# A change to a kernel

A Trainium2 kernel in Tile. Each change is traced through the code before it is run; then its result is given, and at the end why.

## The inputs

From the reference program:

~~~python
D_MODEL = 1024
BATCH = 1
SEQ = 256
DEPTH = 1
A_HEADS = 8
A_HEAD_DIM = 128
IDX_HEADS = 8
IDX_DIM = 64
TOPK_MAX = 256
Q_BLOCK = 128
REL_BUCKETS = 32
REL_MAX_DIST = 128
B_HEADS = 8
B_HEAD_DIM = D_MODEL // B_HEADS
B_CHUNK = 64
C_HEADS = 4
C_QK_DIM = 256
C_V_DIM = 512
C_CHUNK = 128
N_GROUPS = 4
EXPERTS_PER_GROUP = 8
N_EXPERTS = N_GROUPS * EXPERTS_PER_GROUP
EXPERT_TOPK = 2
D_EXPERT = 512
EPS = 1e-6
A_WIDTH = A_HEADS * A_HEAD_DIM
B_WIDTH = B_HEADS * B_HEAD_DIM
C_QK_WIDTH = C_HEADS * C_QK_DIM
C_V_WIDTH = C_HEADS * C_V_DIM
IN_SPLITS = (A_WIDTH, A_WIDTH, A_WIDTH, IDX_HEADS * IDX_DIM, IDX_DIM, IDX_HEADS,
             B_WIDTH, B_WIDTH, B_WIDTH, B_WIDTH,
             C_QK_WIDTH, C_QK_WIDTH, C_V_WIDTH, C_V_WIDTH,
             D_MODEL, D_MODEL, D_MODEL)
N_IN = sum(IN_SPLITS)
DEPTH_2 = 2
N_A = DEPTH_2 // 2
N_B = DEPTH_2 - N_A
D_FF = ((8 * D_MODEL // 3 + 127) // 128) * 128
FFN_RES_SCALE = 0.5
D_A = 2 * D_MODEL
CHUNK = 128
SGU_GROUPS = 8
def setup_inputs(seed=0):
    out = dict(first_inputs(seed))
    for name, value in second_inputs(seed + 1).items():
        if name != "x":
            out[name + "_2"] = value
    return out
def setup_inputs(seed=0):
    import zlib
    import numpy as np
    out = dict(_drawn_inputs(seed))
    spreads = {}
    factors = {'norm2_g': 2.765,
     'hgrn_norm_g': 4.145,
     'router_group_b': 64.0,
     'router_expert_b': 8.0,
     'ffn_norm_2': 3.866,
     'mix_norm_2': 3.916,
     'a_ln_g_2': 33.074,
     'a_ln_b_2': 32.238,
     'a_b_s_2': 4.81,
     'kv_norm_2': 20.349,
     'final_norm_2': 8.328}
    for name, (base, spread) in spreads.items():
        noise = np.random.default_rng([zlib.crc32(name.encode()), seed]).standard_normal(out[name].shape)
        drawn = base * np.exp(spread * noise) if base else spread * noise
        out[name] = jnp.asarray(drawn.astype(out[name].dtype))
    for name, factor in factors.items():
        out[name] = (out[name] * factor).astype(out[name].dtype)
    return out
~~~

## The kernel

This version passes the check below. Parts that the changes do not touch are left out, as marked.

~~~python
import numpy as np
from contextlib import ExitStack, contextmanager
import concourse.bass as bass
import concourse.tile as tile
from concourse import mybir
from concourse.bass import ds
F32 = mybir.dt.float32
F32R = mybir.dt.float32r
I32 = mybir.dt.int32
U8 = mybir.dt.uint8
AF = mybir.ActivationFunctionType
OP = mybir.AluOpType
AX = mybir.AxisListType
PSUM = bass.MemoryType.PSUM
DRAM = bass.MemoryType.DRAM
D = 1024
S = 256
KT = D // 128
NEG = -1.0e38
REPL = -3.4e38
EPS = 1e-6
NE = 32
DE = 512
CAP = 64
DFF = 2816
NF = DFF // 128
AH = 8
BH = 8
CH = 4
NB8 = 9
WS, WSX, WHL, WHX = 3, 5, 3, 2
ADA_EVERY, ADA_FROM = 3, 6
SECOND = 1, 3
FRONT = 4
XG = 11
TCK = dict(schedule_with_timeline_sim=True)
def pack_b(w):
    k, n = w.shape
    return w.reshape(k // 128, 128, n // 256, 256).transpose(2, 1, 0, 3).reshape(n // 256, 128, -1)
def pack_a(w):
    k, n = w.shape
    return w.reshape(k // 512, 4, 128, n // 512, 512).transpose(3, 0, 2, 1, 4).reshape(-1, 128, 2048)
def pack_o(w):
    k = w.shape[0]
    return w.reshape(k // 256, 2, 128, 1024).transpose(0, 2, 1, 3).reshape(k // 256, 128, 2048)
def col(v):
    return v.reshape(-1, 128).T
# ... lines 48 to 50 left out
    ident = np.eye(128, dtype=np.float32)
# ... lines 52 to 90 left out
CONST_M = ["before", "i2", "iota"]
CONST_G = ["upto"]
CONST_S = ["strict"]
def cat_consts(names, cs):
    return np.ascontiguousarray(np.concatenate([cs[n] for n in names], 1))
# ... lines 96 to 154 left out
class Program:
    def __init__(self, tc, d, out, dbg=None, cap_limit=CAP):
# ... lines 157 to 161 left out
        self.res = self.edge = None
# ... lines 163 to 168 left out
    def dbg(self, name, ap):
        if name in self.dbgs:
            if self.res is not None:
                for t in range(2):
                    self.res(t)
                self.res = None
            self.nc.sync.dma_start(self.dbgs[name], ap)
    def stage(self, ap, n=2048):
        if self.ahead:
            return self.ahead.pop(0)
        i = self.nws
        self.nws += 1
        if self.wsx is not None and i % (WS + self.nx[0]) >= WS:
            ws = self.wsx.tile([128, 2048], F32, name="wsx", bufs=self.nx[0])
        else:
            ws = self.stg.tile([128, 2048], F32, name="ws", bufs=WS)
        self.nc.sync.dma_start(ws[:, :n], ap)
        return ws
    def load_ahead(self, aps):
        self.ahead = [self.stage(ap) for ap in aps]
    def weights(self, ap, kt, n=2048):
        nc = self.nc
        ws = self.stage(ap, n)
        m, per, w = n // 2, kt // 2, n // kt
        behind = self.behind
        if self.nfront < FRONT:
            behind = self.fronts.get(min(self.nfront, 2) - 1)
            self.nfront += 1
        parts = []
        for i in range(2):
            if self.wsx is not None and self.nhalf % (WHL + self.nx[1]) >= WHL:
                wh = self.wsx.tile([128, 1024], F32R, name="whx", bufs=self.nx[1])
                wl = self.wsx.tile([128, 1024], F32R, name="wlx", bufs=self.nx[1])
            else:
                wh = self.stg.tile([128, 1024], F32R, name="wh", bufs=WHL)
                wl = self.stg.tile([128, 1024], F32R, name="wl", bufs=WHL)
            src = ws[:, i * m:i * m + m]
            self.nhalf += 1
            w1 = nc.scalar.copy(wh[:, :m], src)
            w2 = nc.vector.tensor_sub(wl[:, :m], src, wh[:, :m].bitcast(F32))
            if behind:
                self.no_sync(w1, behind[0])
                self.no_sync(w2, behind[1])
            parts.append((wh, wl))
        self.nunit += 1
        if self.jobs and self.nunit >= ADA_FROM and self.nunit % ADA_EVERY == 0:
            self.jobs.pop(0)()
        next(self.steps, None)
        def get(k, c0=0, c1=w):
            o = (k % per) * w
            return tuple(p[:, o + c0:o + c1] for p in parts[k // per])
        return get
    def mm3(self, out, lh, ll, rh, rl, start, stop):
        mm = self.nc.tensor.matmul
        mm(out, ll, rh, start=start, stop=False)
        mm(out, lh, rl, start=False, stop=False)
        mm(out, lh, rh, start=False, stop=stop)
    def unit_b(self, ap, hi, lo, kt=KT, n=2):
        w = self.weights(ap, kt)
        ps = self.psum.tile([128, n, S], F32, name="mm", tag="mm", bufs=4)
        for j in range(n):
            for k in range(kt):
                self.mm3(ps[:, j], *w(k, j * 128, j * 128 + 128), hi[:, k], lo[:, k], k == 0, k == kt - 1)
        return ps
    def mms(self, n=1, tag="mm"):
        ps = [self.psum.tile([128, 512], F32, name=tag, tag=tag, bufs=4) for _ in range(n)]
        return ps if n > 1 else ps[0]
    def block_a(self, aps, hi, lo, mid=None, between=None):
        ps = self.mms(2)
        last = 4 * len(aps) - 1
        for i, ap in enumerate(aps):
            w = self.weights(ap, 4)
            for t in range(2):
# ... lines 242 to 245 left out
                if i == 0 and t == 0 and between is not None:
                    between()
            if i == 0 and mid is not None:
                mid()
        return ps
    def acc4(self):
        return [[self.psum.tile([128, 512], F32, name="bg", tag="bg", bufs=4) for _ in range(2)] for _ in range(2)]
    def unit_o(self, acc, ap, pairs, first, last, mid=None):
        w = self.weights(ap, 2)
        if last:
            order = [(k, t, h) for t in range(2) for h in range(2) for k in range(2)]
        else:
            order = [(k, t, h) for k in range(2) for t in range(2) for h in range(2)]
        for i, (k, t, h) in enumerate(order):
            ts = slice(t * 128, t * 128 + 128)
            self.mm3(acc[t][h], pairs[k][0][:, ts], pairs[k][1][:, ts], *w(k, h * 512, h * 512 + 512), first and k == 0, last and k == 1)
            if i == 3 and mid is not None:
                mid()
    def split(self, hi, lo, src):
        self.nc.scalar.copy(hi, src)
        self.nc.vector.tensor_sub(lo, src, hi.bitcast(F32))
    def evac(self, out, src, scale=None):
        self.flip ^= 1
        if self.flip:
            if scale is None:
                self.nc.scalar.copy(out, src)
            else:
                self.nc.scalar.activation(out, src, AF.Copy, scale=scale)
        else:
            if scale is None:
                self.nc.vector.tensor_copy(out, src)
            else:
                self.nc.vector.tensor_scalar(out, src, scale, None, op0=OP.mult)
    def rms(self, junk, name="rs"):
        nc = self.nc
        ss = self.small.tile([128, 2], F32, name="ss", bufs=2)
        rs = self.small.tile([128, 2], F32, name=name, bufs=2)
        for t in range(2):
            ins = nc.scalar.activation(junk, self.x[:, t], AF.Square, accum_out=ss[:, t:t + 1])
            if self.edge:
                self.chain(self.edge[1], ins)
        self.edge = None
        nc.vector.tensor_scalar(ss, ss, 1.0 / D, EPS, op0=OP.mult, op1=OP.add)
        nc.gpsimd.tensor_tensor(out=rs, in0=ss, in1=self.mhalf[:, :2], op=OP.pow)
        return rs
    def xt_split(self, specs):
        nc = self.nc
        def tile_of(t):
            ts = slice(t * 128, t * 128 + 128)
            if self.res is not None:
                self.res(t)
            if t:
                self.res = None
            elif self.edge:
                self.fronts, self.nfront = {}, 0
            pss = self.mms(2)
            for k in range(KT):
                nc.tensor.transpose(pss[k % 2][:, (k // 2) * 128:(k // 2) * 128 + 128],
                                    self.x[:, t, k * 128:k * 128 + 128], self.ident)
            for gain, hi, lo in specs:
                for k in range(KT):
                    src = pss[k % 2][:, (k // 2) * 128:(k // 2) * 128 + 128]
                    h = nc.scalar.activation(hi[:, k, ts], src, AF.Copy, scale=gain[:, k:k + 1])
                    l = nc.vector.scalar_tensor_tensor(lo[:, k, ts], src, gain[:, k:k + 1], hi[:, k, ts].bitcast(F32),
                                                       op0=OP.mult, op1=OP.subtract)
                    if self.edge:
                        self.chain(self.edge[0], l)
                        self.chain(self.edge[1], h)
                        self.fronts[t] = h, l
        return tile_of
    def t_split(self, src, hi, lo, n, gain=None):
        nc = self.nc
        for i in range(0, n, 2):
            ps = self.mms().rearrange("p (a b) -> p a b", a=2)
            for j in range(2):
                for t in range(2):
                    nc.tensor.transpose(ps[:, j, t * 128:t * 128 + 128], src(i + j, t), self.ident)
            c = slice(i, i + 2)
            if gain is None:
                self.split(hi[:, c], lo[:, c], ps)
            else:
                nc.scalar.activation(hi[:, c], ps, AF.Copy, scale=gain)
                nc.vector.scalar_tensor_tensor(lo[:, c], ps, gain, hi[:, c].bitcast(F32), op0=OP.mult, op1=OP.subtract)
    def row(self, pool, ap, n=1024, name="row", **kw):
        r = pool.tile([128, n], F32, name=name, **kw)
        self.nc.sync.dma_start(r, ap.to_broadcast([128, n]))
        return r
    def run(self):
        tc, nc, d = self.tc, self.nc, self.d
        with ExitStack() as es:
            self.main = es.enter_context(tc.tile_pool(name="main", bufs=1))
            self.small = es.enter_context(tc.tile_pool(name="small", bufs=1))
            self.stg = es.enter_context(tc.tile_pool(name="stg", bufs=3))
            self.psum = es.enter_context(tc.tile_pool(name="psum", bufs=4, space=PSUM))
            self.dram = es.enter_context(tc.tile_pool(name="scr", bufs=1, space=DRAM))
            main = self.main
            self.cm = main.tile([128, KT], F32, name="cm")
            nc.sync.dma_start(self.cm, d["c"])
            self.x = main.tile([128, 2, 1024], F32, name="x")
            for t in range(2):
                nc.sync.dma_start(self.x[:, t], d["x"][t * 128:t * 128 + 128])
            k0 = main.tile([128, 256], F32, name="k0")
            nc.sync.dma_start(k0, d["k0"])
            self.ident, self.anti = k0[:, :128], k0[:, 128:]
            self.ones = main.tile([128, 128], F32, name="ones")
            nc.vector.memset(self.ones, 1.0)
            self.mhalf = main.tile([128, 32], F32, name="mhalf")
            nc.vector.memset(self.mhalf, -0.5)
            self.cc = main.tile([128, d["cols"].shape[1]], F32, name="cc")
            nc.sync.dma_start(self.cc, d["cols"])
            self.hi = main.tile([128, KT, S], F32R, name="hi")
            self.lo = main.tile([128, KT, S], F32R, name="lo")
            self.modscr = self.dram.tile([6, 1024], F32, name="modscr")
            self.rowp = es.enter_context(tc.tile_pool(name="rowp", bufs=1))
            self.km = self.rowp.tile([128, 320], F32, name="km")
            with tc.tile_pool(name="mix", bufs=1) as self.mix:
# ... lines 362 to 364 left out
            self.wsx, self.nx = es.enter_context(tc.tile_pool(name="wsx2", bufs=1)), SECOND
            self.ffn(0, fg)
            self.dbg("f0", self.x)
            with tc.tile_pool(name="sgu", bufs=1) as self.sgup:
# ... lines 369 to 371 left out
            self.kvp = es.enter_context(tc.tile_pool(name="kv", bufs=1))
            with tc.tile_pool(name="kvt", bufs=1) as kvt:
                self.ffn(2, between=self.kv(kvt))
            self.dbg("f1", self.x)
            with tc.tile_pool(name="sb", bufs=1) as self.sbp:
# ... lines 377 to 379 left out
            with tc.tile_pool(name="fin", bufs=1) as fin:
                self.last_norm(fin)
    def last_norm(self, fin):
        nc = self.nc
        g = self.row(fin, self.d["rows"][1:2], name="fing")
        junk = fin.tile([128, 512], F32, name="xn")
        for t in range(2):
            self.res(t)
            ss = self.small.tile([128, 2], F32, name="ss", bufs=2)
            rs = self.small.tile([128, 1], F32, name="rsl", bufs=2)
            for h in range(2):
                nc.scalar.activation(junk, self.x[:, t, h * 512:h * 512 + 512], AF.Square, accum_out=ss[:, h:h + 1])
            nc.vector.tensor_scalar(ss[:, 0:1], ss[:, 0:1], 1.0 / D, EPS, op0=OP.mult, op1=OP.add)
            nc.vector.scalar_tensor_tensor(ss[:, 1:2], ss[:, 1:2], 1.0 / D, ss[:, 0:1], op0=OP.mult, op1=OP.add)
            nc.gpsimd.tensor_tensor(out=rs, in0=ss[:, 1:2], in1=self.mhalf[:, :1], op=OP.pow)
            for h in range(2):
                c = slice(h * 512, h * 512 + 512)
                o = fin.tile([128, 512], F32, name="o", bufs=4)
                nc.vector.scalar_tensor_tensor(o, self.x[:, t, c], rs, g[:, c], op0=OP.mult, op1=OP.mult)
                nc.sync.dma_start(self.out[t * 128:t * 128 + 128, c], o)
    def ada_first(self, xt):
        nc = self.nc
        units = {}
        for u in range(4):
            for chunk in (1, 0):
                if u or not chunk:
                    ws = self.b8([128, 2048], name="adaf")
                else:
                    ws = self.mix.tile([128, 2048], F32, name="adw", bufs=1)
# ... lines 409 to 412 left out
        a1 = self.small.tile([128, KT], F32, name="a1")
        sh1 = self.small.tile([128, KT], F32, name="sh1")
        psum, rows = {}, {}
        pe, dve = [], []
        def row(u, chunk, n):
            ws, pr = units[u, chunk], self.mms(tag="bg")
            for k in range(n, KT):
                self.chain(pe, nc.tensor.matmul(pr[:1, :256], self.sc[:, k:k + 1], ws[:, k * 256:k * 256 + 256],
                                                start=(k == n), stop=(k == KT - 1)))
            r = rows[u, chunk] = self.mix.tile([1, 256], F32, name="arow", bufs=2)
            nc.scalar.copy(r, pr[:1, :256])
        def sums(u, chunk, o, acc=None):
            ps, r = self.mms(tag="bg"), rows.get((u, chunk))
            for j in range(2):
                c = slice(j * 128, j * 128 + 128)
                if acc is not None:
                    self.chain(pe, nc.tensor.matmul(ps[:, j:j + 1], acc[:, c], self.ones[:, 0:1], start=True, stop=r is None))
                if r is not None:
                    self.chain(pe, nc.tensor.matmul(ps[:, j:j + 1], r[:, c], self.ones[:1, 0:1], start=acc is None, stop=True))
            c = slice(2 * u, 2 * u + 2)
            self.chain(dve, nc.vector.tensor_add(o[:, c], ps[:, :2], self.cc[:, 8 + 8 * chunk + 2 * u:10 + 8 * chunk + 2 * u]))
        def weigh(u):
            acc = self.small.tile([128, 256], F32, name="acc", bufs=3)
            self.weigh_sum(units[u, 0], acc, 4 if u == 3 else KT, dve)
            return acc
        row(0, 1, 0)
        acc = weigh(0)
        for u in range(4):
# ... lines 441 to 449 left out
            for k in (2 * u, 2 * u + 1):
                h = self.small.tile([128, S], F32, name="hn", tag="tmp", bufs=2)
# ... lines 452 to 456 left out
            for k, h in zip((2 * u, 2 * u + 1), hs):
                self.chain(dve, nc.vector.tensor_sub(self.lo[:, k], h, self.hi[:, k].bitcast(F32)))
    def chain(self, order, ins):
        if order:
            self.no_sync(ins, order[-1])
        order.append(ins)
    def no_sync(self, later, earlier):
        self.tc.add_manual_dep(later.ins, earlier.ins.name,
                               mybir.DependencyInfo(mybir.DependencyClass.NoSync, mybir.DependencyReason.DATA),
                               reason="order")
    def weigh_sum(self, ws, acc, n=KT, order=None):
        for k in range(n):
            w, s = ws[:, k * 256:k * 256 + 256], self.sc[:, k:k + 1]
            if k == 0:
                ins = self.nc.vector.tensor_scalar(acc, w, s, None, op0=OP.mult)
            else:
                ins = self.nc.vector.scalar_tensor_tensor(acc, w, s, acc, op0=OP.mult, op1=OP.add)
            if order is not None:
                self.chain(order, ins)
    def sum_rows(self, acc, o, chunk, u):
        nc = self.nc
        ps = self.mms()
        for j in range(2):
            nc.tensor.matmul(ps[:, j:j + 1], acc[:, j * 128:j * 128 + 128], self.ones[:, 0:1], start=True, stop=True)
        nc.vector.tensor_add(o[:, 2 * u:2 * u + 2], ps[:, :2], self.cc[:, 8 + 8 * chunk + 2 * u:10 + 8 * chunk + 2 * u])
    def ada_jobs(self, chunk, done):
        nc = self.nc
        o = self.small.tile([128, KT], F32, name=f"ada{chunk}")
        accs = {}
        def step(u):
            if u:
                self.sum_rows(accs[u - 1], o, chunk, u - 1)
            if u == 4:
                done(o)
                return
            ws = self.mix.tile([128, 2048], F32, name="adw", bufs=1)
            nc.sync.dma_start(ws, self.d["ada"][chunk * 4 + u])
            accs[u] = self.small.tile([128, 256], F32, name="acc", bufs=3)
            self.weigh_sum(ws, accs[u])
        return [lambda u=u: step(u) for u in range(5)]
    def ada_row(self, chunk, o):
        nc = self.nc
        ps = self.mms()
        nc.tensor.transpose(ps[:KT, :128], o, self.ident)
        r = self.small.tile([KT, 128], F32, name="adar", bufs=1)
        nc.scalar.copy(r, ps[:KT, :128])
        nc.sync.dma_start(self.modscr[chunk:chunk + 1].rearrange("a (n p) -> (a n) p", p=128), r)
    def mod_row(self, pool, chunk, **kw):
        return self.row(pool, self.modscr[chunk:chunk + 1], name=f"row{chunk}", **kw)
    def later_ada(self):
        nc, d = self.nc, self.d
        def scale2(o):
            self.a2c = self.small.tile([128, KT], F32, name="a2c")
            nc.vector.scalar_tensor_tensor(self.a2c, o, 1.0, self.cc[:, 129:137], op0=OP.add, op1=OP.mult)
            self.ada_row(4, self.a2c)
            rw = self.rw = self.mix.tile([128, KT, 36], F32, name="rw")
            nc.sync.dma_start(rw, d["rw"].rearrange("p (k c) -> p k c", k=KT))
            self.rwa = self.rowp.tile([128, KT, 36], F32, name="rwa")
            nc.vector.tensor_mul(self.rwa, rw, self.a2c[:, :, None].to_broadcast([128, KT, 36]))
        def shift2(o):
            self.ada_row(3, o)
            rb = self.small.tile([1, 36], F32, name="rb")
            nc.sync.dma_start(rb, d["rb"])
            ps = self.mms()
            for k in range(KT):
                nc.tensor.matmul(ps[:1, :36], o[:, k:k + 1], self.rw[:, k], start=(k == 0), stop=(k == KT - 1))
            nc.vector.tensor_add(rb, rb, ps[:1, :36])
            ps = self.mms()
            nc.tensor.matmul(ps[:, :36], self.ones[:1], rb, start=True, stop=True)
            self.base = self.small.tile([128, 36], F32, name="rbase")
            nc.vector.tensor_copy(self.base, ps[:, :36])
        def gate1(o):
            self.ada_row(2, o)
            self.gt1 = self.mod_row(self.rowp, 2, tag="row", bufs=2)
        def gate2(o):
            self.ada_row(5, o)
            self.gt2 = self.mod_row(self.rowp, 5, tag="row", bufs=2)
        return self.ada_jobs(4, scale2) + self.ada_jobs(3, shift2) + self.ada_jobs(2, gate1) + self.ada_jobs(5, gate2)
    def b8(self, shape, dt=F32, name="b8"):
        return self.mix.tile(shape, dt, name=name, tag="b8", bufs=NB8)
    def gemm_b(self, off, n, store):
        for u in range(n):
            store(u, self.unit_b(self.d["w_b"][off + u], self.hi, self.lo))
    def hybrid(self):
        nc, d, mix = self.nc, self.d, self.mix
        hi, lo = self.hi, self.lo
        self.sc = self.small.tile([128, KT], F32, name="scm")
# ... lines 544 to 564 left out
        k1 = mix.tile([128, d["k1"].shape[1]], F32, name="k1")
# ... lines 566 to 573 left out
        ik = mix.tile([128, S], F32, name="ik")
        ikw = mix.tile([128, S], F32, name="ikw")
        iw = mix.tile([128, 2, 8], F32, name="iw")
# ... lines 577 to 622 left out
        at = self.retention_scores(cqr, ckr)
        self.branch(32, obs, 4, mg, False)
        ocs = self.retention(at, cv, oc)
        self.branch(36, ocs, 8, mg, False, nk=4)
        self.dbg("mg", mg)
        while self.jobs:
            self.jobs.pop(0)()
        nc.sync.dma_start(self.km, d["km"])
        mh, ml = self.b8([128, KT, S], F32R, name="mh"), self.b8([128, KT, S], F32R, name="ml")
        self.t_split(lambda c, t: mg[:, t, c * 128:c * 128 + 128], mh, ml, KT)
        acc = self.acc4()
        for u in range(4):
            self.unit_o(acc, d["w_out"][u], [(mh[:, 2 * u + j], ml[:, 2 * u + j]) for j in range(2)], u == 0, u == 3)
        for t in range(2):
            for h in range(2):
                c = slice(h * 512, h * 512 + 512)
                tmp = self.small.tile([128, 512], F32, name="tmp", bufs=2)
                nc.vector.tensor_mul(tmp, acc[t][h], self.gt1[:, c])
                nc.vector.tensor_add(self.x[:, t, c], self.x[:, t, c], tmp)
        self.dbg("x1", self.x)
    def proj_a(self, off, nb, store):
        for b in range(nb):
            ps = self.block_a([self.d["w_a"][off + 2 * b], self.d["w_a"][off + 2 * b + 1]], self.hi, self.lo)
            for t in range(2):
                store(t, b, ps[t])
    def silu_to(self, out, ps):
        s = self.small.tile([128, 512], F32, name="tmp", bufs=2)
        self.nc.scalar.activation(s, ps, AF.Sigmoid)
        self.nc.vector.tensor_mul(out, ps, s)
    def branch(self, goff, o, woff, mg, first, nk=2):
        nc, d = self.nc, self.d
        sg = self.b8([128, 2, 1024], name="sg")
# ... lines 655 to 664 left out
    def bias_table(self):
        nc, d = self.nc, self.d
        rel = self.small.tile([32, AH], F32, name="rel")
        nc.sync.dma_start(rel, d["rel"])
        ps = self.psum.tile([128, 512], F32, name="bg", tag="bg", bufs=4)
        nc.tensor.matmul(ps[:AH, :384], rel, self.kk["bucket"][:32], start=True, stop=True)
        g = self.small.tile([AH, 384], F32, name="relg", tag="tmp", bufs=2)
        nc.scalar.copy(g, ps[:AH, :384])
        scr = self.dram.tile([AH, 384], F32, name="relscr")
# ... lines 674 to 677 left out
        for h2 in range(AH // 2):
            ps = self.psum.tile([128, 2, S], F32, name="bg", tag="bg", bufs=4)
            nc.tensor.matmul(ps, self.anti, rev[:, 2 * h2:2 * h2 + 2], start=True, stop=True)
            self.evac(self.bias[:, 2 * h2:2 * h2 + 2], ps)
    def select(self, t, iq, ik, iw):
        nc, mix = self.nc, self.mix
        cneg = self.kk["cneg"]
        W = 128 * (t + 1)
        ts = slice(t * 128, t * 128 + 128)
        sc = mix.tile([128, S], F32, name="score", bufs=2)
        for hp in range(2):
# ... lines 689 to 693 left out
            for j in range(2):
                rl = mix.tile([128, 2, S], F32, name="relu", bufs=2)
# ... lines 696 to 706 left out
        for r in range(8):
            m8 = self.small.tile([128, 8], F32, name="m8", bufs=2)
# ... lines 709 to 713 left out
    def softmax(self, t, sc, aq, ak):
        nc = self.nc
        W = 128 * (t + 1)
        ts = slice(t * 128, t * 128 + 128)
# ... lines 718 to 726 left out
        mx = self.small.tile([128, AH], F32, name="mx", bufs=2)
        sm = self.small.tile([128, AH], F32, name="sm", bufs=2)
# ... lines 729 to 735 left out
    def attend(self, pr, av, oa):
        nc, mix = self.nc, self.mix
        for h2 in range(4):
            po = self.mms(tag="bg").rearrange("p (a b) -> p a b", a=2)
            for j in range(2):
# ... lines 741 to 745 left out
                pt = mix.tile([128, 384], F32, name="pt", bufs=2)
# ... lines 747 to 753 left out
    def gated_decay(self, f, q):
        nc, mix = self.nc, self.mix
        raw = self.cc[:, 120:128]
        mxl = self.small.tile([128, KT], F32, name="lbm")
        lbs = self.small.tile([128, KT], F32, name="lbs")
        lbe = self.small.tile([128, KT], F32, name="lbe")
# ... lines 760 to 765 left out
        lb = self.small.tile([128, KT], F32, name="lb")
        om = self.small.tile([128, KT], F32, name="lbo")
# ... lines 768 to 777 left out
        lev = self.mix.tile([128, 576], U8, name="lev")
# ... lines 779 to 786 left out
            def later(a):
                return a if i == 0 else a.rearrange("p h (b z c) -> p h b z c", z=2, c=c)[:, :, :, 1]
            def heads(a):
                return a if i == 0 else a.rearrange("p h (b c) -> p h b c", c=c)
# ... lines 791 to 808 left out
        for i in range(7):
            c = 1 << i
            for g in range(2):
# ... lines 812 to 819 left out
                if i < 6:
                    tn = mix.tile([128, 512 >> (i % 2)], F32, name=f"tot{i % 2}", bufs=2)[:, :nb]
# ... lines 822 to 824 left out
        for g in range(2):
            ps = self.psum.tile([128, 4, 128], F32, name="bg", tag="bg", bufs=4)
# ... lines 827 to 829 left out
    def decay_out(self, att, bi, ob):
# ... lines 831 to 833 left out
        ms = self.small.tile([128, 16], F32, name="msb")
        rs = self.small.tile([128, 16], F32, name="rsb")
        pss = []
        for t in range(2):
            for g in range(2):
                ps = self.psum.tile([128, 4, 128], F32, name="bg", tag="bg", bufs=4)
# ... lines 840 to 848 left out
                for j in range(4):
                    jk = self.small.tile([128, 512], F32, name="sqj", bufs=1)
# ... lines 851 to 871 left out
        tmp = self.b8([128, 2, CH, S], name="rot")
# ... lines 873 to 879 left out
    def retention_scores(self, q, k):
        nc = self.nc
        dec = self.kk["dec"].rearrange("p (h t) -> p h t", h=CH)
        at = self.b8([128, CH, 384], name="attc")
        for h in range(CH):
            ps = self.psum.tile([128, 384], F32, name="bg", tag="bg", bufs=4)
# ... lines 886 to 892 left out
    def retention(self, at, v, oc):
        nc = self.nc
        out = [(self.b8([128, 8, S], F32R, name="och"), self.b8([128, 8, S], F32R, name="ocl")) for _ in range(2)]
        for t in range(2):
            ms = self.small.tile([128, CH], F32, name="msc", bufs=2)
            rs = self.small.tile([128, CH], F32, name="rsc", bufs=2)
            pss = []
            for h in range(CH):
                hc = slice(h * 512, h * 512 + 512)
                ps = self.psum.tile([128, 512], F32, name="bg", tag="bg", bufs=4)
# ... lines 903 to 908 left out
                jk = self.small.tile([128, 512], F32, name="sqj", bufs=1)
# ... lines 910 to 920 left out
    def experts(self):
        tc, d = self.tc, self.d
        with tc.tile_pool(name="wsx", bufs=1) as self.wsx:
            km = self.km
            with tc.tile_pool(name="moer", bufs=1) as self.moer:
                rank, gate, topi, rgs = self.route(km)
            C, V = self.cap_limit, self.nc.vector
            iota = km[:, 192:320]
            io = iota
            if C < CAP:
                io = self.wsx.tile([128, 128], F32, name="iocap")
# ... lines 932 to 934 left out
            with tc.tile_pool(name="moew", bufs=1) as self.moew:
                yp = self.acc4()
                pend = None
                for q in range(NE // 4):
                    e4 = slice(4 * q, 4 * q + 4)
                    oh = self.moew.tile([128, 2, 4, CAP], F32R, name="oh", bufs=2)
                    V.tensor_tensor(oh, io[:, None, None, :CAP].to_broadcast([128, 2, 4, CAP]),
                                    rank[:, :, e4, None].to_broadcast([128, 2, 4, CAP]), op=OP.is_equal)
                    xg = [self.moew.tile([128, 4, 2, CAP], F32R, name="xg", bufs=XG) for _ in range(KT)]
# ... lines 944 to 955 left out
    def route(self, km):
        nc, d, moer, small = self.nc, self.d, self.moer, self.small
        before, iota = km[:, :128], km[:, 192:320]
        a2, sh2 = self.mod_row(moer, 4), self.mod_row(moer, 3)
        self.load_ahead([d["w_e"][i // 4, i % 4] for i in range(WS + WSX)])
        ones = moer.tile([128, 128], F32R, name="ones_r")
        nc.gpsimd.tensor_copy(ones, self.ones)
        earlier = moer.tile([128, 128], F32R, name="before_r")
        nc.gpsimd.tensor_copy(earlier, before)
        xT = moer.tile([128, 2, KT, 128], F32, name="xT")
# ... lines 966 to 975 left out
        h2 = moer.tile([128, 2, 1024], F32, name="h2")
# ... lines 977 to 979 left out
        def sm(n, name):
            return small.tile([128, 2, n], F32, name=name)
        V = nc.vector
# ... lines 983 to 985 left out
        pm = small.tile([128, 8], F32, name="pm")
        V.tensor_scalar(pm, iota[:, :8], -100.0, None, op0=OP.add)
        def first_max(src, n, name):
            m, e, i = sm(1, name + "m"), sm(n, name + "e"), sm(1, name + "i")
            V.tensor_reduce(m, src, axis=AX.X, op=OP.max)
            V.tensor_tensor(e, src, m.to_broadcast([128, 2, n]), op=OP.is_equal)
            V.tensor_mul(e, e, pm[:, None, :n].to_broadcast([128, 2, n]))
            V.tensor_reduce(i, e, axis=AX.X, op=OP.min)
            V.tensor_tensor(e, pm[:, None, :n].to_broadcast([128, 2, n]), i.to_broadcast([128, 2, n]), op=OP.is_equal)
            return m, e
# ... lines 996 to 1002 left out
        ig, ip = sm(8, "ig"), small.tile([128, 2, 4, 8], F32, name="ip")
# ... lines 1004 to 1016 left out
        ws, ss = sm(8, "wsel"), sm(8, "ssel")
# ... lines 1018 to 1021 left out
        gate = small.tile([128, 2, NE], F32, name="gate")
        sel = small.tile([128, 2, NE], F32R, name="sel")
        rank = small.tile([128, 2, NE], F32, name="rank")
# ... lines 1025 to 1034 left out
        top = small.tile([128, 1], F32, name="top")
        topi = small.tile([1, 1], I32, name="topi")
# ... lines 1037 to 1040 left out
        rgs = small.tile([128, NE, 4], F32, name="rgs")
# ... lines 1042 to 1054 left out
    def expert(self, e, j, oh, xg, gate, i2, yp, pend):
        nc, d, moe = self.nc, self.d, self.moew
        pt = self.psum.tile([128, 512], F32, name="mm", tag="mm", bufs=4)
        od = moe.tile([128, 2, 2, CAP], F32, name="od", bufs=2)
# ... lines 1059 to 1063 left out
        ot = moe.tile([128, S], F32R, name="ot", bufs=3)
        gs = moe.tile([128, 1], F32, name="gsl", bufs=3)
# ... lines 1066 to 1068 left out
        for z in range(2):
            ps = self.psum.tile([128, 512], F32, name="mm", tag="mm", bufs=4)
# ... lines 1071 to 1078 left out
            s = moe.tile([128, 512], F32, name=f"gu{z}", bufs=2)
# ... lines 1080 to 1083 left out
        pf = self.psum.tile([128, 2, 4, CAP], F32, name="mm", tag="mm", bufs=4)
# ... lines 1085 to 1087 left out
        a = moe.tile([128, 4, CAP], F32, name="act", bufs=2)
        al = moe.tile([128, 4, 2, CAP], F32R, name="agl", bufs=2)
# ... lines 1090 to 1094 left out
    def expert_down(self, e, al, ot, gs, yp, last=False):
        nc, moe = self.nc, self.moew
        w = [self.weights(self.d["w_e"][e, 4 + u], 2) for u in range(2)]
        for h in range(2):
            ps = self.psum.tile([128, 512], F32, name="mm", tag="mm", bufs=4)
# ... lines 1100 to 1104 left out
            dh = moe.tile([128, 512], F32R, name="dh", bufs=2)
            dl = moe.tile([128, 512], F32R, name="dl", bufs=2)
# ... lines 1107 to 1112 left out
    def overflow(self, topi, rgs, iota):
        nc, d, tc = self.nc, self.d, self.tc
        C = self.cap_limit
        n = nc.values_load(topi[0:1, 0:1], min_val=0, max_val=S)
        rg = self.dram.tile([NE, 128, 4], F32, name="rgscr")
        with tc.If(n > C):
            nc.sync.dma_start(rg.rearrange("e p c -> p e c"), rgs)
            with tc.For_i(0, NE) as e:
                with tc.tile_pool(name="ov", bufs=1) as ov:
                    r = ov.tile([128, 4], F32, name="r")
                    nc.sync.dma_start(r, rg[ds(e, 1)].rearrange("a p c -> p (a c)"))
                    for c0 in range(C, S, 128):
                        oh = ov.tile([128, 2, 128], F32, name="ooh")
                        rc = ov.tile([128, 2], F32, name="rc")
# ... lines 1127 to 1129 left out
                        ot = ov.tile([128, 2, 128], F32, name="oot")
                        pt = self.psum.tile([128, 2, 128], F32, name="mm", tag="mm", bufs=4)
# ... lines 1132 to 1134 left out
                        pg = self.psum.tile([128, 2], F32, name="mm", tag="mm", bufs=4)
                        for t in range(2):
                            nc.tensor.matmul(pg[:, 0:1], oh[:, t], r[:, 2 + t:3 + t], start=(t == 0), stop=(t == 1))
                        gs = ov.tile([128, 1], F32, name="ogs")
                        nc.vector.tensor_copy(gs, pg[:, 0:1])
                        xg = ov.tile([128, KT, 128], F32, name="oxg")
                        for k in range(KT):
                            ps = self.psum.tile([128, 128], F32, name="mm", tag="mm", bufs=4)
# ... lines 1143 to 1150 left out
                        for z in range(2):
                            ps = self.psum.tile([128, 512], F32, name="mm", tag="mm", bufs=4)
                            for u in range(2):
                                ws = ov.tile([128, 2048], F32, name="ows", bufs=2)
# ... lines 1155 to 1158 left out
                            s = ov.tile([128, 512], F32, name=f"osb{z}")
# ... lines 1160 to 1164 left out
                        at = ov.tile([128, 4, 128], F32, name="oat")
                        pt = self.psum.tile([128, 4, 128], F32, name="mm", tag="mm", bufs=4)
# ... lines 1167 to 1169 left out
                        ps = [self.psum.tile([128, 512], F32, name="mm", tag="mm", bufs=4) for _ in range(2)]
                        for u in range(2):
                            ws = ov.tile([128, 2048], F32, name="ows", bufs=2)
# ... lines 1173 to 1178 left out
                        dn = ov.tile([128, 1024], F32, name="odn")
# ... lines 1180 to 1182 left out
                        for t in range(2):
                            for h in range(2):
                                c = slice(h * 512, h * 512 + 512)
                                ps = self.psum.tile([128, 512], F32, name="mm", tag="mm", bufs=4)
                                nc.tensor.matmul(ps, ot[:, t], dn[:, c], start=True, stop=True)
                                nc.vector.tensor_add(self.x[:, t, c], self.x[:, t, c], ps)
    def ffn(self, i, final=None, between=iter(())):
        nc, d = self.nc, self.d
        n = NF // 2
        with self.tc.tile_pool(name="ffn", bufs=1) as fp:
            gain = self.cc[:, 64 + 8 * i:72 + 8 * i]
            if final is not None:
                both = self.small.tile([128, KT], F32, name="gg")
# ... lines 1196 to 1200 left out
            def pair(u):
                ah = fp.tile([128, 2, S], F32R, name="fh", bufs=3)
                al = fp.tile([128, 2, S], F32R, name="fl", bufs=3)
                pairs[u] = [(ah[:, j], al[:, j]) for j in range(2)]
                return ah, al
            a = fp.tile([128, 2, S], F32, name="fa")
# ... lines 1207 to 1215 left out
            junk = fp.tile([128, 1024], F32, name="xn")
# ... lines 1217 to 1225 left out
            for t in range(2):
                s = fp.tile([128, S], F32, name="fs", bufs=2)
# ... lines 1228 to 1231 left out
            for u in range(1, n):
                g, v = fp.tile([128, 2, S], F32, name="fg", bufs=2), fp.tile([128, 2, S], F32, name="fu", bufs=2)
# ... lines 1234 to 1244 left out
    def token_row(self, pool, rs):
        nc = self.nc
        dg = pool.tile([128, 2, 128], F32, name="rdiag")
        for t in range(2):
            nc.vector.tensor_scalar(dg[:, t], self.ident, rs[:, t:t + 1], None, op0=OP.mult)
        ps = self.mms()[:, :S]
        nc.tensor.matmul(ps, self.ones, dg, start=True, stop=True)
        row = pool.tile([128, S], F32, name="rrow")
        nc.scalar.copy(row, ps)
        return row
    def residual(self, acc, scale):
        nc = self.nc
        self.edge = [], []
        def res(t):
            for h in range(2):
                c = slice(h * 512, h * 512 + 512)
                x = self.x[:, t, c]
                if isinstance(scale, float):
                    ins = nc.vector.scalar_tensor_tensor(x, acc[t][h], scale, x, op0=OP.mult, op1=OP.add)
                else:
                    tmp = self.small.tile([128, 512], F32, name="tmp", bufs=2)
                    self.chain(self.edge[0], nc.vector.tensor_mul(tmp, acc[t][h], scale[:, c]))
                    ins = nc.vector.tensor_add(x, x, tmp)
                self.chain(self.edge[0], ins)
        self.res = res
    def sgu(self):
        nc, d, sp, small = self.nc, self.d, self.sgup, self.small
        G = 8
        kg = sp.tile([128, 128], F32, name="kg")
        nc.sync.dma_start(kg, d["kg"])
        wst = sp.tile([128, G, 128], F32, name="wst")
        nc.sync.dma_start(wst, d["w_s"].rearrange("p (g t) -> p g t", g=G))
        bs = sp.tile([128, G], F32, name="bs")
# ... lines 1278 to 1282 left out
        v = sp.tile([128, 2, 2048], F32, name="v")
        us = sp.tile([128, 2, 2048], F32, name="us")
        st = small.tile([128, 2, 4, 6], F32, name="bnst")
# ... lines 1286 to 1295 left out
        mv = small.tile([128, 2, 2], F32, name="mv")
        rs = small.tile([128, 2], F32, name="lnr")
        rsum = small.tile([128, G], F32, name="rsum")
# ... lines 1299 to 1317 left out
        acc = self.acc4()
        def mix(g):
            c = slice(g * 256, g * 256 + 256)
            ps = self.mms().rearrange("p (a b) -> p a b", a=2)
            for t in range(2):
                nc.tensor.matmul(ps[:, t], wst[:, g], v[:, t, c], start=True, stop=True)
            for t in range(2):
                m = sp.tile([128, 256], F32, name="m", bufs=2)
                nc.vector.scalar_tensor_tensor(m, lb[:, c], rsum[:, g:g + 1], ps[:, t], op0=OP.mult, op1=OP.add)
                nc.vector.scalar_tensor_tensor(us[:, t, c], m, bs[:, g:g + 1], us[:, t, c], op0=OP.add, op1=OP.mult)
        pairs = {}
        def turn(g):
            uh = sp.tile([128, 2, S], F32R, name="uh", bufs=3)
            ul = sp.tile([128, 2, S], F32R, name="ul", bufs=3)
            self.t_split(lambda c, t: us[:, t, g * 256 + c * 128:g * 256 + c * 128 + 128], uh, ul, 2)
            pairs[g] = [(uh[:, j], ul[:, j]) for j in range(2)]
# ... lines 1334 to 1341 left out
    def kv(self, kt):
        nc, d, kp = self.nc, self.d, self.kvp
        self.kT = kp.tile([128, 4, S], F32, name="kT")
        self.vr = kp.tile([128, 2, 256], F32, name="vr")
        kh = kt.tile([128, KT, S], F32R, name="kh")
        kl = kt.tile([128, KT, S], F32R, name="kl")
# ... lines 1348 to 1352 left out
        kv = kt.tile([128, 2, 2, 512], F32, name="kvx")
# ... lines 1354 to 1372 left out
    def stick(self):
        nc, d, sp = self.nc, self.d, self.sbp
        va = sp.tile([128, S], F32, name="valid")
        nc.sync.dma_start(va[:, :128], d["ks"])
        nc.vector.memset(va[:, 128:], 1.0)
        iv4 = sp.tile([128, 4, S], F32, name="iv4")
        iv40 = sp.tile([128, 4, 128], F32, name="iv40")
# ... lines 1380 to 1384 left out
        q0 = sp.tile([128, 2, S], F32, name="q0")
# ... lines 1386 to 1394 left out
        rs = self.rms(sp.tile([128, 1024], F32, name="xn"))
        sc = self.small.tile([128, 2, 2], F32, name="sbs")
        nc.vector.tensor_scalar(sc[:, 0], rs, 0.125, None, op0=OP.mult)
        nc.vector.tensor_scalar(sc[:, 1], rs, -0.125, None, op0=OP.mult)
        acc = self.acc4()
        aw, pairs, qs = {}, {}, {}
        def query(g):
            if g:
                ps = self.unit_b(d["w_q"][g], self.hi, self.lo)
            else:
                ps = self.mms().rearrange("p (a b) -> p a b", a=2)
                for j in range(2):
                    for t in range(2):
                        nc.tensor.transpose(ps[:, j, t * 128:t * 128 + 128], q0[:, t, j * 128:j * 128 + 128], self.ident)
            qs[g] = sp.tile([128, 2, S], F32, name="qT", bufs=3)
            self.evac(qs[g], ps)
        def weigh(g):
            aw[g] = []
            for t in range(2):
                W = 128 * (t + 1)
                ts = slice(t * 128, t * 128 + 128)
                be = sp.tile([128, 4 * S], F32, name="be", bufs=4)
                sg = sp.tile([128, 4 * S], F32, name="sg", bufs=2)
                sn = sp.tile([128, 4 * S + 8], F32, name="sn", bufs=2)
# ... lines 1419 to 1436 left out
        def values(g):
            oh = sp.tile([128, 2, S], F32R, name="oh", bufs=2)
            ol = sp.tile([128, 2, S], F32R, name="ol", bufs=2)
            pts = []
            for j in range(4):
# ... lines 1442 to 1447 left out
                ptt = sp.tile([128, 384], F32, name="pt", bufs=4)
                nc.scalar.copy(ptt, pt[:, :384])
                pts.append(ptt)
            vz = sp.tile([128, 2, 2, 128], F32, name="vz", bufs=2)
# ... lines 1452 to 1477 left out
    def __init__(self, a, b):
        self.t = (a, b)
    def __getitem__(self, ix):
        k = ix[1]
        return self.t[k // 8][(ix[0], k % 8) + tuple(ix[2:])]
def build(arrays, out_ap, nc, dbg=None, **kw):
    aps = {n: nc.dram_tensor("in_" + n, v.shape, mybir.dt.from_np(v.dtype), kind="ExternalInput").ap() for n, v in arrays.items()}
    with tile.TileContext(nc, **TCK) as tc:
        Program(tc, aps, out_ap, dbg, **kw).run()
def kernel(**inputs):
    import concourse.bacc as bacc
    from concourse.bass_utils import run_bass_kernel_spmd
    arrays = pack(inputs)
    nc = bacc.Bacc("TRN2", target_bir_lowering=False, num_devices=1)
    out = nc.dram_tensor("out_dram", (S, D), F32, kind="ExternalOutput").ap()
    build(arrays, out, nc)
    r = run_bass_kernel_spmd(nc, [{"in_" + n: v for n, v in arrays.items()}], core_ids=[0])
    return np.asarray(r.results[0]["out_dram"]).reshape(1, S, D)
~~~

## The check

Each version is built for the chip and then run in the instruction-level simulator with its race detector on. The run must end, and the outputs must be finite and agree with the reference within bounds. A version can fail by a data race, a semaphore race, a deadlock, NaN or inf, wrong values, a read of memory that it has not written, or a refusal by the build. The simulator fills memory that was never written with NaN and refuses most reads of bytes that still belong to an earlier tile. Tile gives a tile its slot at its first write; tiles of one tag take their slots in the order in which the code first writes them, while other ready work may be reordered; a deadlock over slots is found when the kernel is built. The race detector takes semaphore waits and drains, with what follows from them, as order. Queue order serves between TensorE's matmuls and transposes, except in the row-tile case below; on another engine it does not order a compute instruction's write after an earlier compute instruction's read, whatever the distance. It also counts as data races, when nothing orders them, two engines on one PSUM bank and 32-partition quadrant, reads included; two matmuls from different row tiles of one tiling mode into one bank and quadrant; and two Pool instructions in which different Q7 cores both read or both write the same 16 partitions, the cores being counted from each operand's start partition. A wait on an engine's compute instruction covers its earlier compute instructions. Most reads of SBUF or PSUM bytes last written under another tensor's name are refused, padding included.

## Change 1, to the kernel above

~~~diff
--- before.py
+++ after.py
@@ -159,7 +159,7 @@
         self.flip = 0
         self.nws = self.nhalf = 0
         self.wsx, self.nx = None, (WSX, WHX)
-        self.res = self.edge = None
+        self.res = self.edge = self.rest = None
         self.nfront = FRONT
         self.ahead = []
         self.jobs = []
@@ -169,9 +169,12 @@
     def dbg(self, name, ap):
         if name in self.dbgs:
             if self.res is not None:
+                if self.rest:
+                    self.rest()
                 for t in range(2):
-                    self.res(t)
-                self.res = None
+                    for h in range(2):
+                        self.res(t, h)
+                self.res = self.edge = self.rest = None
             self.nc.sync.dma_start(self.dbgs[name], ap)
     def stage(self, ap, n=2048):
         if self.ahead:
@@ -220,9 +223,10 @@
         return get
     def mm3(self, out, lh, ll, rh, rl, start, stop):
         mm = self.nc.tensor.matmul
-        mm(out, ll, rh, start=start, stop=False)
+        first = mm(out, ll, rh, start=start, stop=False)
         mm(out, lh, rl, start=False, stop=False)
         mm(out, lh, rh, start=False, stop=stop)
+        return first
     def unit_b(self, ap, hi, lo, kt=KT, n=2):
         w = self.weights(ap, kt)
         ps = self.psum.tile([128, n, S], F32, name="mm", tag="mm", bufs=4)
@@ -256,11 +260,14 @@
             order = [(k, t, h) for t in range(2) for h in range(2) for k in range(2)]
         else:
             order = [(k, t, h) for k in range(2) for t in range(2) for h in range(2)]
-        for i, (k, t, h) in enumerate(order):
+        def mms(k, t, h):
             ts = slice(t * 128, t * 128 + 128)
-            self.mm3(acc[t][h], pairs[k][0][:, ts], pairs[k][1][:, ts], *w(k, h * 512, h * 512 + 512), first and k == 0, last and k == 1)
+            return self.mm3(acc[t][h], pairs[k][0][:, ts], pairs[k][1][:, ts], *w(k, h * 512, h * 512 + 512), first and k == 0, last and k == 1)
+        for i, kth in enumerate(order[:6] if last else order):
+            mms(*kth)
             if i == 3 and mid is not None:
                 mid()
+        self.rest = (lambda: [mms(*kth) for kth in order[6:]][0]) if last else None
     def split(self, hi, lo, src):
         self.nc.scalar.copy(hi, src)
         self.nc.vector.tensor_sub(lo, src, hi.bitcast(F32))
@@ -292,25 +299,32 @@
         nc = self.nc
         def tile_of(t):
             ts = slice(t * 128, t * 128 + 128)
-            if self.res is not None:
-                self.res(t)
-            if t:
-                self.res = None
-            elif self.edge:
+            edge = self.edge
+            if edge and t == 0:
                 self.fronts, self.nfront = {}, 0
+                for h in range(2):
+                    self.res(0, h)
             pss = self.mms(2)
             for k in range(KT):
-                nc.tensor.transpose(pss[k % 2][:, (k // 2) * 128:(k // 2) * 128 + 128],
-                                    self.x[:, t, k * 128:k * 128 + 128], self.ident)
+                ins = nc.tensor.transpose(pss[k % 2][:, (k // 2) * 128:(k // 2) * 128 + 128],
+                                          self.x[:, t, k * 128:k * 128 + 128], self.ident)
+            if edge and t == 0:
+                if self.rest:
+                    self.no_sync(self.rest(), ins)
+                self.rest = None
+                self.res(1, 0)
             for gain, hi, lo in specs:
                 for k in range(KT):
+                    if edge and t == 0 and k == 4:
+                        self.res(1, 1)
+                        self.res = None
                     src = pss[k % 2][:, (k // 2) * 128:(k // 2) * 128 + 128]
                     h = nc.scalar.activation(hi[:, k, ts], src, AF.Copy, scale=gain[:, k:k + 1])
                     l = nc.vector.scalar_tensor_tensor(lo[:, k, ts], src, gain[:, k:k + 1], hi[:, k, ts].bitcast(F32),
                                                        op0=OP.mult, op1=OP.subtract)
-                    if self.edge:
-                        self.chain(self.edge[0], l)
-                        self.chain(self.edge[1], h)
+                    if edge:
+                        self.chain(edge[0], l)
+                        self.chain(edge[1], h)
                         self.fronts[t] = h, l
         return tile_of
     def t_split(self, src, hi, lo, n, gain=None):
@@ -384,7 +398,10 @@
         g = self.row(fin, self.d["rows"][1:2], name="fing")
         junk = fin.tile([128, 512], F32, name="xn")
         for t in range(2):
-            self.res(t)
+            if t:
+                self.rest()
+            for h in range(2):
+                self.res(t, h)
             ss = self.small.tile([128, 2], F32, name="ss", bufs=2)
             rs = self.small.tile([128, 1], F32, name="rsl", bufs=2)
             for h in range(2):
@@ -1255,17 +1272,16 @@
     def residual(self, acc, scale):
         nc = self.nc
         self.edge = [], []
-        def res(t):
-            for h in range(2):
-                c = slice(h * 512, h * 512 + 512)
-                x = self.x[:, t, c]
-                if isinstance(scale, float):
-                    ins = nc.vector.scalar_tensor_tensor(x, acc[t][h], scale, x, op0=OP.mult, op1=OP.add)
-                else:
-                    tmp = self.small.tile([128, 512], F32, name="tmp", bufs=2)
-                    self.chain(self.edge[0], nc.vector.tensor_mul(tmp, acc[t][h], scale[:, c]))
-                    ins = nc.vector.tensor_add(x, x, tmp)
-                self.chain(self.edge[0], ins)
+        def res(t, h):
+            c = slice(h * 512, h * 512 + 512)
+            x = self.x[:, t, c]
+            if isinstance(scale, float):
+                ins = nc.vector.scalar_tensor_tensor(x, acc[t][h], scale, x, op0=OP.mult, op1=OP.add)
+            else:
+                tmp = self.small.tile([128, 512], F32, name="tmp", bufs=2)
+                self.chain(self.edge[0], nc.vector.tensor_mul(tmp, acc[t][h], scale[:, c]))
+                ins = nc.vector.tensor_add(x, x, tmp)
+            self.chain(self.edge[0], ins)
         self.res = res
     def sgu(self):
         nc, d, sp, small = self.nc, self.d, self.sgup, self.small
~~~

### Trace

1. The diff, hunk by hunk.
 - `__init__`: adds `self.rest = None`.
 - `dbg`: calls `self.rest()`, then `res(t, h)` for four pairs, then clears `res`, `edge` and `rest`.
 - `mm3`: returns its first matmul.
 - `unit_o`: when `last` is true it issues `order[:6]` and stores `order[6:]` in a closure `self.rest`; otherwise it sets `self.rest = None`. Touches the PSUM tag "bg" (accumulators), the `wh`/`wl` tiles and the `pairs` tiles.
 - `xt_split`: the residual is taken at h granularity; `self.rest()` is issued after the t = 0 transposes with a no-sync edge; `res(1, 0)` and `res(1, 1)` move earlier.
 - `last_norm`: calls `self.rest()` before t = 1.
 - `residual`: `res(t)` becomes `res(t, h)`.

2. `unit_o` by hand with `last`. `order = [(k, t, h) for t in range(2) for h in range(2) for k in range(2)]` gives (0,0,0), (1,0,0), (0,0,1), (1,0,1), (0,1,0), (1,1,0), (0,1,1), (1,1,1). The first six finish acc[0][0], acc[0][1] and acc[1][0]. The deferred two are both of acc[1][1], k = 0 and k = 1, the second with `stop=True`. `mid` at i == 3 still fires. In `weights(ap, 2)`, `per` is 1, so the closure holds both `wh`/`wl` pairs of that unit as well as `pairs`. The closure's `first` and `last` are bound per call, so the flags are right.

3. `rest` returns `[...][0]`, the first matmul of (0,1,1), because `mm3` now returns `first`. `no_sync(self.rest(), ins)` reads `later.ins` and `earlier.ins.name`; both are instruction objects as in the other uses. This is legal.

4. Normal edge between two users, such as `ffn` followed by `sgu`: does acc[1][1] get completed before it is read? In `tile_of(0)` the trace order is res(0,0), res(0,1), transposes, `rest()`, res(1,0), four hi/lo pairs, res(1,1). The read of acc[1][1] is traced after `rest()`, so the dependency is a true read-after-write. `self.x[:, 1]` is written in res(1, *) before `tile_of(1)` transposes it. The accumulators are still the newest "bg" tiles at that point, on the printed lines. That edge closes.

5. `last_norm`: t = 0 takes res(0,0), res(0,1); at t = 1 `self.rest()` precedes res(1, *). Closed, provided `ffn` ends with a `last` call to `unit_o`, whose lines are left out.

6. Which callers of `unit_o` pass `last` without using `residual`? The tail of `hybrid` is printed: `self.unit_o(acc, d["w_out"][u], [...], u == 0, u == 3)`. At u = 0, 1, 2 all eight groups are issued. At u = 3 only six are, and `self.rest` holds the two for acc[1][1]. Next comes `for t in range(2): for h in range(2): ... nc.vector.tensor_mul(tmp, acc[t][h], self.gt1[:, c])`, which no hunk touches. No call to `self.rest()` stands between.

7. Does something else there call it? `self.dbg("x1", self.x)` acts only if the name is in `dbgs`, and calls `rest` only under `self.res is not None`; it also comes after the read. So (t, h) = (1, 1) is read after units 0 to 2 only: tokens 128 to 255, columns 512 to 1023 lack rows 768 to 1023 of the contraction. That PSUM region has been written, so the read itself is of a partial sum; the Trainium skill's PSUM page says the hardware allows a synchronised read in the middle of a group. On its own this would be a wrong value in `x` on the chip.

8. What becomes of the stale closure? `self.rest` stays set after `hybrid`. `experts` takes `yp = self.acc4()`, four tiles of tag "bg" with `bufs=4`. `expert_down` fetches its weights itself by `self.weights(..., 2)`; its printed lines show no `unit_o`, though part is left out. Then `ffn(0, fg)` runs. If the experts hand over `yp` through `residual`, as the non-float `scale` branch suggests, `edge` is set when `tile_of(0)` runs ahead of the first `unit_o` of that `ffn`; those lines are left out.

9. At that point `if self.rest: self.no_sync(self.rest(), ins)` fires the closure of `hybrid`. It traces six matmuls that write the old acc[1][1] and read the old `mh`/`ml` and the old `wh`/`wl`. These are therefore late accessors of tiles that later code has to replace.

10. Which slots does that hold? A tile's release depends on all its accessors. The old acc[1][1] keeps one of four "bg" slots until the late matmuls have run, while `yp` needs all four. `mh` and `ml` are tag "b8" of the pool `mix`, whose `with` block ends before `self.wsx, self.nx = es.enter_context(...)`, so that space is due to later pools, among them `wsx2` and `ffn`. Two of the three `wh` and two of the three `wl` slots are held too.

11. Can the late matmuls run first? Their first carries an edge after `ins`, the last t = 0 transpose. That transpose reads `self.x[:, 0]`, written by res(0, h), which reads acc[0][h], that is `yp[0][0]` and `yp[0][1]` with all experts summed. The chain is: release of the old tiles ← stale matmuls ← transposes ← residual ← experts' accumulation. The experts' sums in turn come after weights, pools and "bg" slots that wait for those releases: only three "bg" slots can be freed for four `yp` tiles, and TensorE's later instructions for `yp` stand ahead of the transposes. Likewise the `ffn` hi/lo path uses space that `mix` held.

12. Correction to step 11: `yp[0][*]` could in principle take the three free slots, so the "bg" tag alone does not prove the cycle. The stalled fourth `yp` tile, the weights slots and the space of the closed pool add to it: each accumulator of one expert shares `dh`/`dl` (two slots each), which cannot turn over while one of the four `yp` targets has no slot. After two halves in flight, all further experts stop, so `yp[0][*]` never completes. That closes the cycle.

13. Remaining places: `self.fronts` and `nfront` are reset as before; `edge = self.edge` is captured at entry, and `rms` clears `self.edge` later, so t = 1 chains may differ only in no-sync order. The `dbg` path is inactive in the normal build. No new fault there.

14. Weighing: the untouched tail of `hybrid` certainly leaves the closure unrun, so a wrong `x` is built in on every schedule. The stale closure is met earlier, while building, since its late accesses hold slots that its own predecessors need. A deadlock over slots found by the build is forecast first.

Verdict before the run: it deadlocks (chance of passing: 3 in 100).

### Result

The version deadlocked.

~~~text
DeadlockException: Deadlock detected!
Tile ws_5974 (needed by I-5975, InstDMACopy from kernel.py::188) is waiting for a slot of tag 'ws' (without tag= or offset=, a tile's tag is its name) of pool 'stg' (bufs=3); all of that tag's slots are held by ws_5274, ws_5276, ws_5278.
If the tiles on a line above must be live at the same time, raise bufs= for their tag or give some of them another tag.
  line 1509, in kernel: build(arrays, out, nc)
  line 1501, in build: with tile.TileContext(nc, **TCK) as tc:
~~~

## Trying a fix

Steps 6 and 8 to 12 found it: the unrun closure of `hybrid`. I-5975, the DMA in `stage`, waits for `ws_5974`; `ws_5274`, `ws_5276` and `ws_5278` are likely the early expert weights of `load_ahead`. `hybrid` must run `self.rest` before reading `acc`.

~~~diff
--- before.py
+++ after.py
@@ -651,4 +651,6 @@
         for u in range(4):
             self.unit_o(acc, d["w_out"][u], [(mh[:, 2 * u + j], ml[:, 2 * u + j]) for j in range(2)], u == 0, u == 3)
+        self.rest()
+        self.rest = None
         for t in range(2):
             for h in range(2):
~~~

All eight groups of the last `w_out` unit are now traced before `acc[1][1]` is read, and no stale closure reaches the first `ffn`. Deferral remains at the edges with `residual`. The risk lies there: a closure traced after its pool has closed still reads `pairs`, and holds two `wh`/`wl` pairs and one "bg" slot meanwhile. Its edge follows only t = 0 transposes, so no cycle shows on printed lines, but left-out lines of `ffn`, `sgu` and `stick` could close one. Chance of passing: 77 in 100.

The patched version passed the check.

The run confirms that issuing the deferred matmuls before `hybrid` reads `acc` clears the deadlock, and that the left-out lines of `ffn`, `sgu` and `stick` close no other cycle in the check; the patched version was not run on a chip. The patch cures the fault and gives up deferral only at `hybrid`'s end, which has no `residual` to fire a closure. That the three held `ws` tiles are `load_ahead`'s remains a guess.

## Why change 1 failed

The rule is Tile's: a tile's release depends on all its accessors, those traced late included. A closure that fires behind transposes which themselves need the experts' results therefore holds its slots across all the work in between; the handover of `yp` through `residual` lies in left-out lines.

Before the change, `unit_o` issued all of `order` itself, so the last access to the old `acc`, to `mh` and `ml` and to that unit's `wh`/`wl` was traced before the experts began. Running the closure before the reads restores that and completes the sum.

On a chip. The build stops while the instructions are being ordered, so no program exists and nothing reaches a chip.

The trace in hindsight. The forecast was right, and by the real cause: steps 6, 8 and 9 find the unrun closure and its late firing, and the repair touches exactly that place. The last sentence of step 11 is no part of the cycle: `self.hi` and `self.lo` are tiles of `main`, and the stale matmuls wait for nothing that `ffn` writes after the transposes. The cycle in steps 11 and 12 rests on left-out lines of `experts` and `expert_down`: that the `dh`/`dl` slots stop turning is a guess, and the message names `ws` instead, a tag that the trace did not name. Step 8's handover of `yp` through `residual` is also unseen. The second fault, the partial sum of `acc[1][1]`, is absent from the patched version, where `self.rest()` precedes the reads; no run shows it.

To carry over. When a helper starts to defer its last instructions into a closure, check every caller that passes the triggering flag: one that reads the result directly must run the closure first, and a closure left over that fires later keeps the old tiles' slots until its instructions have run.
